# A change to a kernel

A Trainium2 kernel in Tile. Each change is traced through the code before it is run; then its result is given, and at the end why.

## The inputs

From the reference program:

~~~python
D_MODEL = 1024
BATCH = 1
SEQ = 1024
DEPTH = 1
CONV_W = D_MODEL
CONV_K = 3
M_HEADS = 8
M_V = D_MODEL
M_DV = M_V // M_HEADS
M_DK = M_DV // 2
M_QK = M_HEADS * M_DK
QK_CONV_K = 4
CHUNK = 64
P_HEADS = 8
N_KEYS = 128
N_EXPERTS = N_KEYS * N_KEYS
P_TOPK = 16
P_DQ = 256
P_DKH = P_DQ // 2
P_BLOCK = 128
EPS = 1e-6
_IN_SIZES = (CONV_W, CONV_W, CONV_W, M_QK, M_QK, M_V, M_V, M_HEADS, M_HEADS, D_MODEL, D_MODEL)
IN_WIDTH = sum(_IN_SIZES)
SPLIT_IDX = tuple(int(s) for s in np.cumsum(_IN_SIZES)[:-1])
kernel_name = "hybrid_conv_mlstm_peer_block"
_drawn_inputs = setup_inputs
def setup_inputs(seed: int = 0) -> dict:
    key = jax.random.key(seed)
    ks = jax.random.split(key, 24)
    L, D = DEPTH, D_MODEL
    def nrm(k, shape, scale):
        return jax.random.normal(k, shape, jnp.float32) * scale
    return {
        "x": nrm(ks[0], (BATCH, SEQ, D), 1.0),
        "c": nrm(ks[1], (BATCH, D), 1.0),
        "w_ada": nrm(ks[2], (L, D, 6 * D), 0.2 * D ** -0.5),
        "b_ada": nrm(ks[3], (L, 6 * D), 0.02),
        "norm1_pre": 1.0 + nrm(ks[4], (L, D), 0.05),
        "norm1_post": 1.0 + nrm(ks[5], (L, D), 0.05),
        "w_in": nrm(ks[6], (L, D, IN_WIDTH), D ** -0.5),
        "conv_a_w": nrm(ks[7], (L, CONV_K, CONV_W), CONV_K ** -0.5),
        "conv_qk_w": nrm(ks[8], (L, QK_CONV_K, 2 * M_QK), QK_CONV_K ** -0.5),
        "b_igate": nrm(ks[9], (L, M_HEADS), 0.1),
        "b_fgate": jnp.linspace(3.0, 6.0, M_HEADS, dtype=jnp.float32)[None, :] + nrm(ks[10], (L, M_HEADS), 0.1),
        "mh_norm_w": 1.0 + nrm(ks[11], (L, M_V), 0.05),
        "w_branch_a": nrm(ks[12], (L, CONV_W, D), CONV_W ** -0.5),
        "w_branch_m": nrm(ks[13], (L, M_V, D), M_V ** -0.5),
        "w_out": nrm(ks[14], (L, D, D), D ** -0.5),
        "norm2_pre": 1.0 + nrm(ks[15], (L, D), 0.05),
        "norm2_post": 1.0 + nrm(ks[16], (L, D), 0.05),
        "peer_wq": nrm(ks[17], (L, D, P_HEADS * P_DQ), D ** -0.5),
        "peer_subkeys": nrm(ks[18], (L, P_HEADS, 2, N_KEYS, P_DKH), P_DKH ** -0.5),
        "peer_u": nrm(ks[19], (L, N_EXPERTS, D), D ** -0.5),
        "peer_v": nrm(ks[20], (L, N_EXPERTS, D), D ** -0.5),
    }
def setup_inputs(seed=0):
    import zlib
    import numpy as np
    out = dict(_drawn_inputs(seed))
    spreads = {}
    factors = {'norm1_pre': 3.208,
     'norm1_post': 4.194,
     'b_igate': 200.0,
     'mh_norm_w': 7.074,
     'norm2_post': 8.0}
    for name, (base, spread) in spreads.items():
        noise = np.random.default_rng([zlib.crc32(name.encode()), seed]).standard_normal(out[name].shape)
        drawn = base * np.exp(spread * noise) if base else spread * noise
        out[name] = __import__('jax').numpy.asarray(drawn.astype(out[name].dtype))
    for name, factor in factors.items():
        out[name] = (out[name] * factor).astype(out[name].dtype)
    return out
~~~

## The kernel

This version passes the check below.

~~~python
from contextlib import ExitStack
import concourse.bass as bass
import concourse.tile as tile
from concourse import mybir
from concourse._compat import with_exitstack
F32 = mybir.dt.float32
F32R = mybir.dt.float32r
BF = mybir.dt.bfloat16
F16 = mybir.dt.float16
I32 = mybir.dt.int32
U32 = mybir.dt.uint32
U16 = mybir.dt.uint16
AF = mybir.ActivationFunctionType
OP = mybir.AluOpType
AX = mybir.AxisListType
PSUM = bass.MemoryType.PSUM
DRAM = bass.MemoryType.DRAM
T = 1024
D = 1024
ND = D // 128
TH = 512
NB = TH // 128
H = 8
DV = 128
NK = 128
TOPK = 16
EPS = 1e-6
NEG = -3.0e38
NG = 4
TD = T - 128 * NG
NBD = TD // 128
HD = 4
UGB = 5
LAG = 3
MAN = True
GSC = 4096.0
GRP = 4
RATE1 = 2.5
RATE2 = 2.6
CNT = [TOPK // (a + 1) for a in range(TOPK)]
OFF = [sum(CNT[:a]) for a in range(TOPK + 1)]
NCAND = OFF[TOPK]
DBG = {}
@with_exitstack
def block_kernel(ctx, tc, xT, cT, w_ada, b_ada, n1pre, n1post, w_in, w_if, conv_a, conv_qk, b_ig, b_fg,
                 mhw, w_a, w_m, w_out, n2pre, n2post, wq, skT, u_tab, v_tab, uT, out):
    nc = tc.nc
    V, S, G, PE = nc.vector, nc.scalar, nc.gpsimd, nc.tensor
    const = ctx.enter_context(tc.tile_pool(name="const", bufs=1))
    gp = ctx.enter_context(tc.tile_pool(name="gp", bufs=3))
    hp_ = ctx.enter_context(tc.tile_pool(name="hp", bufs=2))
    wp = ctx.enter_context(tc.tile_pool(name="wp", bufs=2))
    ps = ctx.enter_context(tc.tile_pool(name="ps", bufs=1, space=PSUM))
    dr = ctx.enter_context(tc.tile_pool(name="dr", bufs=1, space=DRAM))
    front = ExitStack()
    sp = front.enter_context(tc.tile_pool(name="sp", bufs=1))
    bigp = front.enter_context(tc.tile_pool(name="bigp", bufs=4))
    def dbg(name, ap):
        if name in DBG:
            nc.sync.dma_start(DBG[name], ap)
    def big(shape, dt, name):
        return bigp.tile(shape, dt, name=name, tag="big")
    def pj(shape=None, dt=F32):
        return ps.tile(shape or [128, TH], dt, name="pj", tag="pj", bufs=4)
    def pa(shape, dt=F32):
        return ps.tile(shape, dt, name="pa", tag="acc", bufs=2)
    def pm(shape, dt=F32):
        return ps.tile(shape, dt, name="pm", tag="pm", bufs=2)
    def col(src, n, name):
        t = const.tile([128, n], F32, name=name)
        nc.scalar.dma_start(t, src)
        return t
    ones = const.tile([128, 128], F32, name="ones")
    V.memset(ones, 1.0)
    diff = const.tile([128, 128], I32, name="diff")
    G.iota(diff, pattern=[[1, 128]], base=0, channel_multiplier=-1)
    ident = const.tile([128, 128], F32, name="ident")
    V.tensor_scalar(ident, diff, 0.0, None, op0=OP.is_equal)
    cmaskT = const.tile([128, 128], F32, name="cmaskT")
    V.tensor_scalar(cmaskT, diff, 0.0, 1.0e30, op0=OP.is_lt, op1=OP.mult)
    selh = const.tile([8, H, 64], F32, name="selh")
    V.tensor_copy(selh, ident[0:8, 0:8, None].to_broadcast([8, H, 64]))
    msk32 = const.tile([128, 32, 32], BF, name="msk32")
    G.iota(msk32, pattern=[[1, 32], [-1, 32]], base=0, channel_multiplier=0,
           allow_small_or_imprecise_dtypes=True)
    V.tensor_scalar(msk32, msk32, 0.0, None, op0=OP.is_equal)
    iota16 = const.tile([128, TOPK], BF, name="iota16")
    G.iota(iota16, pattern=[[1, TOPK]], base=0, channel_multiplier=0, allow_small_or_imprecise_dtypes=True)
    offs = const.tile([128, TOPK], BF, name="offs")
    dcnt = const.tile([128, TOPK], F32, name="dcnt")
    iota4 = const.tile([128, 128, 4], F16, name="iota4")
    G.iota(iota4, pattern=[[1, 128], [0, 4]], base=0, channel_multiplier=0, allow_small_or_imprecise_dtypes=True)
    qd = const.tile([128, 4, 32], I32, name="qd")
    G.iota(qd, pattern=[[0, 4], [1, 32]], base=128, channel_multiplier=-1)
    V.tensor_scalar(qd, qd, 31, None, op0=OP.bitwise_and)
    quad = const.tile([128, 128], F32, name="quad")
    V.tensor_scalar(quad, qd.rearrange("p a b -> p (a b)"), 0.0, None, op0=OP.is_equal)
    for a in range(TOPK):
        V.memset(offs[:, a:a + 1], float(OFF[a]))
        V.memset(dcnt[:, a:a + 1], float(128 * CNT[a - 1] if a else 0))
    c_sb = col(cT, ND, "c_sb")
    bada = col(b_ada, 48, "bada")
    n1pre_c = col(n1pre, ND, "n1pre_c")
    n1post_c = col(n1post, ND, "n1post_c")
    n2pre_c = col(n2pre, ND, "n2pre_c")
    n2post_c = col(n2post, ND, "n2post_c")
    mhw_c = col(mhw, ND, "mhw_c")
    ca_c = const.tile([128, ND, 3], F32, name="ca_c")
    nc.scalar.dma_start(ca_c, conv_a)
    cqk_c = const.tile([128, ND, 4], F32, name="cqk_c")
    nc.scalar.dma_start(cqk_c, conv_qk)
    big_c = const.tile([8, 1], F32, name="big_c")
    nc.scalar.dma_start(big_c, b_ig)
    bfg_c = const.tile([8, 1], F32, name="bfg_c")
    nc.scalar.dma_start(bfg_c, b_fg)
    mhw2 = const.tile([128, ND], F32, name="mhw2")
    V.tensor_scalar(mhw2, mhw_c, 0.5, None, op0=OP.mult)
    th = const.tile([128, ND], F32, name="cth")
    S.activation(th, c_sb, AF.Tanh, scale=0.5)
    csil = const.tile([128, ND], F32, name="csil")
    V.scalar_tensor_tensor(csil, th, 1.0, c_sb, op0=OP.add, op1=OP.mult)
    csm = const.tile([128, ND, 32], F32, name="csm")
    V.memset(csm, 0.0)
    V.tensor_scalar(csm[:, :, 0], csil, 0.5, None, op0=OP.mult)
    ada = const.tile([128, 48], F32, name="ada")
    def adaln(j0, j1):
        for j in range(j0, j1):
            w = big([128, ND, 512], F32, "wada")
            nc.sync.dma_start(w, w_ada[j])
            p = pj()
            for dc in range(ND):
                q = dc % 4
                PE.matmul(p[32 * q:32 * q + 32, :], csm[:, dc, :], w[:, dc, :], start=(dc < 4), stop=(dc >= 4),
                          tile_position=(0, 32 * q))
            r = sp.tile([128, 512], F32, name="adar", tag="t512", bufs=4)
            V.tensor_copy(r, p)
            p2 = pm([128, 4])
            for k in range(4):
                PE.matmul(p2[:, k:k + 1], r[:, 128 * k:128 * k + 128], ones[:, 0:1], start=True, stop=True)
            V.tensor_add(ada[:, 4 * j:4 * j + 4], p2, bada[:, 4 * j:4 * j + 4])
    sh1, g1, sh2, g2 = ada[:, 0:8], ada[:, 16:24], ada[:, 24:32], ada[:, 40:48]
    A1 = const.tile([128, ND], F32, name="A1")
    A2 = const.tile([128, ND], F32, name="A2")
    gw1 = const.tile([128, ND], F32, name="gw1")
    gw2 = const.tile([128, ND], F32, name="gw2")
    gw2q = const.tile([128, 256], F32, name="gw2q")
    adaln(0, 4)
    V.scalar_tensor_tensor(A1, ada[:, 8:16], 1.0, n1pre_c, op0=OP.add, op1=OP.mult)
    def diag(j, pool):
        dg = pool.tile([128, 128], F32, name="dg", tag="dg", bufs=1)
        V.tensor_scalar(dg, ident, gw2[:, j:j + 1], None, op0=OP.mult)
        return dg
    def ada_rest():
        adaln(4, 12)
        V.scalar_tensor_tensor(A2, ada[:, 32:40], 1.0, n2pre_c, op0=OP.add, op1=OP.mult)
        V.tensor_mul(gw1, g1, n1post_c)
        V.tensor_mul(gw2, g2, n2post_c)
        p = pm([128, 256])
        for j in range(ND):
            q = j // 2
            PE.matmul(p[32 * q:32 * q + 32, 128 * (j % 2):128 * (j % 2) + 128], ones[:, 0:32], diag(j, sp),
                      start=True, stop=True, tile_position=(0, 32 * q))
        V.tensor_copy(gw2q, p)
    bg, later, count = [], [], [0]
    def pump(n):
        if bg:
            bg[1] += n
            while bg and bg[1] >= 1:
                bg[1] -= 1
                if next(bg[0], None) is None:
                    bg.clear()
        count[0] += 1.0 / ND
        while later and later[0][0] <= count[0]:
            later.pop(0)[1]()
    def halves(src, fill=None):
        out_ = []
        for i in range(ND // HD):
            raw = wp.tile([128, HD, 128], F32, name="wr", tag="wr", bufs=5)
            if fill is None:
                nc.sync.dma_start(raw, src[:, HD * i:HD * i + HD, :])
            else:
                fill(raw, slice(HD * i, HD * i + HD))
            hi = wp.tile([128, HD, 128], F32R, name="wh", tag="wh", bufs=3)
            S.copy(hi, raw)
            lo = wp.tile([128, HD, 128], F32R, name="wl", tag="wl", bufs=3)
            V.tensor_sub(lo, raw, hi.bitcast(F32))
            out_.append((hi, lo))
        return out_
    def proj_w(w, x, n=TH):
        xh, xl = x
        p = pj([128, n])
        for dc in range(ND):
            wh, wl = (z[:, dc % HD, :] for z in w[dc // HD])
            PE.matmul(p, wh, xh[:, dc, :], start=(dc == 0), stop=False)
            PE.matmul(p, wh, xl[:, dc, :], start=False, stop=False)
            PE.matmul(p, wl, xh[:, dc, :], start=False, stop=(dc == ND - 1))
            pump(rate[0] / ND)
        return p
    def proj(src, x):
        return proj_w(halves(src), x)
    def rsqrt(o, s, scale, shape, tag, pool=sp):
        n = shape[0]
        m = pool.tile(shape, F32, name="rs_m", tag=tag, bufs=4 if tag == "t512" else 2)
        V.tensor_scalar(m, s, scale, EPS, op0=OP.mult, op1=OP.add)
        r = o
        S.activation(r, m, AF.Sqrt)
        V.reciprocal(r, r)
        t = pool.tile(shape, F32, name="rs_t", tag=tag, bufs=4 if tag == "t512" else 2)
        V.tensor_mul(t, r, r)
        V.tensor_mul(t, t, m)
        V.tensor_scalar(t, t, -0.5, 1.5, op0=OP.mult, op1=OP.add)
        V.tensor_mul(o, r, t)
    def rms_bcast(x):
        sq = big([128, ND, TH], F32, "sq")
        S.activation(sq, x, AF.Square)
        p = pj()
        for dc in range(ND):
            q = dc % 4
            PE.matmul(p[32 * q:32 * q + 32, :], ones[:, 0:32], sq[:, dc, :], start=(dc < 4), stop=(dc >= 4),
                      tile_position=(0, 32 * q))
        r = sp.tile([128, TH], F32, name="rstd", tag="rstd", bufs=1)
        S.copy(r, p)
        p = pj()
        PE.matmul(p, ones, r, start=True, stop=True)
        rsqrt(r, p, 1.0 / (32 * D), [128, TH], "t512")
        return r
    def norm_mod(x, A, sh, keep):
        r = rms_bcast(x)
        hi = hp_.tile([128, ND, TH], F32R, name="hhi", tag="h")
        lo = hp_.tile([128, ND, TH], F32R, name="hlo", tag="h")
        hf = big([128, ND, TH], F32, "hf") if keep else None
        for dc in range(ND):
            t = sp.tile([128, TH], F32, name="nm", tag="t512", bufs=4)
            V.scalar_tensor_tensor(t, x[:, dc, :], A[:, dc:dc + 1], r, op0=OP.mult, op1=OP.mult)
            f = hf[:, dc, :] if keep else t
            V.tensor_scalar(f, t, sh[:, dc:dc + 1], None, op0=OP.add)
            S.copy(hi[:, dc, :], f)
            V.tensor_sub(lo[:, dc, :], f, hi[:, dc, :].bitcast(F32))
        return (hi, lo), hf
    halo = const.tile([128, ND, 2], F32, name="halo")
    V.memset(halo, 0.0)
    halo_qk = const.tile([128, ND, 3], F32, name="halo_qk")
    V.memset(halo_qk, 0.0)
    m_car = const.tile([8, 1], F32, name="m_car")
    V.memset(m_car, 0.0)
    Cst = const.tile([128, H, DV + 1], F32, name="Cst")
    V.memset(Cst, 0.0)
    T_A, T_M, T_O, T_Q = w_a, w_m, w_out, wq
    x2n_d = dr.tile([T, D], F32, name="x2n_d")
    h2n_d = dr.tile([T, D], F32, name="h2n_d")
    def win(kind, j):
        base = {"c": 0, "b": 8, "x": 16, "q": 24, "k": 28, "v": 32, "o": 40, "ga": 48, "gm": 56}[kind]
        return w_in[base + j]
    def mixer(hf):
        x = big([128, ND, TH], F32, "xt")
        nc.sync.dma_start(x, xT[hf])
        h, _ = norm_mod(x, A1, sh1, False)
        qr = big([128, 8, TH], F32, "qr")
        qs = qr[:, 0:4, :]
        ipre, f, t2, b = (qr[0:8, 4 + k, :] for k in range(4))
        M = sp.tile([8, TH], F32, name="M", tag="t512", bufs=4)
        def fill(raw, sl):
            V.memset(raw, 0.0)
            nc.sync.dma_start(raw[:, :, 0:8], w_if[:, sl, 0:8])
            nc.sync.dma_start(raw[:, :, 32:40], w_if[:, sl, 8:16])
        pi = proj_w(halves(None, fill), h)
        V.tensor_scalar(ipre, pi[0:8], big_c, None, op0=OP.add)
        V.tensor_scalar(f, pi[32:40], bfg_c, None, op0=OP.add)
        S.activation(t2, f, AF.Abs)
        S.activation(t2, t2, AF.Exp, scale=-1.0)
        S.activation(t2, t2, AF.Ln, bias=1.0)
        V.scalar_tensor_tensor(f, f, 0.0, t2, op0=OP.min, op1=OP.subtract)
        chm = sp.tile([8, TH], F32, name="chm", tag="t512", bufs=4)
        V.memset(chm, 1.0)
        V.memset(chm[:, 0:TH:128], 0.0)
        V.tensor_tensor_scan(b, chm, f, 0.0, op0=OP.mult, op1=OP.add)
        a, tmp, d0 = ipre, f, t2
        V.tensor_sub(a, ipre, b)
        V.memset(d0, 0.0)
        V.tensor_copy(d0[:, 128:TH:128], b[:, 127:TH - 1:128])
        V.tensor_tensor_scan(M, d0, a, m_car, op0=OP.add, op1=OP.max)
        mp = sp.tile([8, NB], F32, name="mp")
        V.tensor_copy(mp[:, 0:1], m_car)
        V.tensor_add(mp[:, 1:NB], b[:, 127:TH - 1:128], M[:, 127:TH - 1:128])
        V.tensor_add(m_car, b[:, TH - 1:TH], M[:, TH - 1:TH])
        dec = sp.tile([8, NB], F32, name="dec")
        V.tensor_sub(dec, mp, M[:, 127:TH:128])
        S.activation(dec, dec, AF.Exp)
        r3 = lambda z: z.rearrange("p (c t) -> p c t", c=NB)
        pack = sp.tile([128, TH], F32, name="pack", tag="t512", bufs=4)
        V.memset(pack, 0.0)
        V.tensor_copy(pack[0:8], a)
        V.tensor_sub(r3(tmp), r3(a), M[:, 127:TH:128][:, :, None].to_broadcast([8, NB, 128]))
        S.activation(pack[32:40], tmp, AF.Exp)
        V.tensor_add(tmp, b, M)
        S.activation(pack[64:72], tmp, AF.Exp, scale=-1.0)
        ein = t2
        V.tensor_sub(r3(ein), mp[:, :, None].to_broadcast([8, NB, 128]), r3(M))
        S.activation(ein, ein, AF.Exp)
        Mr = b
        V.tensor_copy(Mr, M)
        pt = pj([128, NB, 128])
        for c in range(NB):
            PE.transpose(pt[:, c, :], pack[:, 128 * c:128 * c + 128], ident)
        pc = sp.tile([128, NB, 72], F32, name="pc", tag="pc", bufs=1)
        V.tensor_copy(pc, pt[:, :, 0:72])
        pd = pm([128, 4, NB])
        for hp in range(4):
            for s in range(2):
                PE.matmul(pd[64 * s:64 * s + 64, hp, :], selh[:, 2 * hp + s, :], dec, start=True, stop=True)
        decc = sp.tile([128, 4, NB], F32, name="decc", tag="decc", bufs=1)
        V.tensor_copy(decc, pd)
        qk = big([128, ND, TH], F32, "qk")
        for j in range(ND):
            p = proj(win("q", j) if j < 4 else win("k", j - 4), h)
            e = sp.tile([128, TH + 3], F32, name="cin", tag="t512", bufs=4)
            V.tensor_copy(e[:, 0:3], halo_qk[:, j, :])
            S.copy(e[:, 3:], p)
            V.tensor_copy(halo_qk[:, j, :], e[:, TH:])
            t = sp.tile([128, TH], F32, name="cacc", tag="t512", bufs=4)
            V.tensor_scalar(t, e[:, 0:TH], cqk_c[:, j, 0:1], None, op0=OP.mult)
            for k in range(1, 4):
                V.scalar_tensor_tensor(t, e[:, k:k + TH], cqk_c[:, j, k:k + 1], t, op0=OP.mult, op1=OP.add)
            S.activation(qk[:, j, :], t, AF.Tanh, scale=0.5)
            V.scalar_tensor_tensor(qk[:, j, :], qk[:, j, :], 1.0, t, op0=OP.add, op1=OP.mult)
            V.tensor_scalar(qk[:, j, :], qk[:, j, :], 0.5, None, op0=OP.mult)
            if j < 4:
                pe = pm([128, TH])
                for s in range(2):
                    PE.matmul(pe[64 * s:64 * s + 64], selh[:, 2 * j + s, :], ein, start=True, stop=True)
                V.scalar_tensor_tensor(qs[:, j, :], qk[:, j, :], 0.125, pe, op0=OP.mult, op1=OP.mult)
        v1 = big([128, NB, H, DV + 1], F32, "v1")
        V.memset(v1[:, :, :, DV:DV + 1], 1.0)
        for hd in range(H):
            p = proj(win("v", hd), h)
            t = sp.tile([128, TH], F32, name="vt", tag="t512", bufs=4)
            S.copy(t, p)
            p2 = pm([128, NB, 128])
            for c in range(NB):
                PE.transpose(p2[:, c, :], t[:, 128 * c:128 * c + 128], ident)
            V.tensor_copy(v1[:, :, hd, 0:DV], p2)
        nums = v1
        for c in range(NB):
            tsl = slice(128 * c, 128 * c + 128)
            W = sp.tile([128, H, 128], F32, name="W", tag="W", bufs=2)
            for g4 in range(2):
                p = pm([128, 4, 128])
                for k in range(4):
                    for s in range(2):
                        PE.matmul(p[64 * s:64 * s + 64, k, :], selh[:, 2 * k + g4, :], Mr[:, tsl],
                                  start=True, stop=True)
                for k in range(4):
                    hd = 2 * k + g4
                    V.scalar_tensor_tensor(W[:, 4 * g4 + k, :], p[:, k, :], pc[:, c, hd:hd + 1], cmaskT,
                                           op0=OP.subtract, op1=OP.max)
            S.activation(W, W, AF.Exp, scale=-1.0)
            for g4 in range(2):
                p = pm([128, 4, 128])
                for k in range(4):
                    o = 64 * g4
                    PE.matmul(p[:, k, :], qk[o:o + 64, 4 + k, tsl], qk[o:o + 64, k, tsl],
                              start=True, stop=True)
                V.scalar_tensor_tensor(W[:, 4 * g4:4 * g4 + 4, :], p, 0.125, W[:, 4 * g4:4 * g4 + 4, :],
                                       op0=OP.mult, op1=OP.mult)
            p = pm([128, 4, 128])
            for k in range(4):
                PE.transpose(p[:, k, :], qk[:, 4 + k, tsl], ident)
            kn = sp.tile([128, H, 64], F32, name="kn", tag="t512", bufs=4)
            V.tensor_mul(kn, p.rearrange("p k (a d) -> p (k a) d", a=2),
                         pc[:, c, 32:40][:, :, None].to_broadcast([128, H, 64]))
            pn = []
            for h0, h1 in ((0, 3), (3, 6), (6, 8)):
                p = pj([128, h1 - h0, DV + 1])
                for hd in range(h0, h1):
                    PE.matmul(p[:, hd - h0, :], W[:, 4 * (hd % 2) + hd // 2, :], v1[:, c, hd, :], start=True, stop=False)
                    PE.matmul(p[:, hd - h0, :], qs[:, hd // 2, tsl], Cst[:, hd, :],
                              start=False, stop=True)
                pn.append((h0, h1, p))
            for g2_ in range(2):
                p = pj([128, 2, DV + 1])
                for k in range(2):
                    for s in range(2):
                        hd = 4 * g2_ + 2 * k + s
                        PE.matmul(p[64 * s:64 * s + 64, k, :], kn[:, hd, :], v1[:, c, hd, :],
                                  start=True, stop=True)
                for k in range(2):
                    hp = 2 * g2_ + k
                    for s in range(2):
                        r = slice(64 * s, 64 * s + 64)
                        V.scalar_tensor_tensor(Cst[r, 2 * hp + s, :], Cst[r, 2 * hp + s, :], decc[r, hp, c:c + 1],
                                               p[r, k, :], op0=OP.mult, op1=OP.add)
            for h0, h1, p in pn:
                S.copy(nums[:, c, h0:h1, :], p)
        den = sp.tile([128, NB, H], F32, name="den", tag="den")
        S.activation(den, nums[:, :, :, DV], AF.Abs)
        V.tensor_max(den, den, pc[:, :, 64:72])
        V.reciprocal(den, den)
        ss = sp.tile([128, NB, H], F32, name="ss", tag="ss")
        for c in range(NB):
            sq = sp.tile([128, H, DV], F32, name="sqh", tag="W", bufs=2)
            V.tensor_mul(sq, nums[:, c, :, 0:DV], den[:, c, :, None].to_broadcast([128, H, DV]))
            V.tensor_copy(nums[:, c, :, 0:DV], sq)
            V.tensor_mul(sq, sq, sq)
            V.tensor_reduce(ss[:, c, :], sq, axis=AX.X, op=OP.add)
        fac = sp.tile([128, NB, H], F32, name="fac", tag="fac")
        rsqrt(fac, ss, 1.0 / DV, [128, NB, H], "rs32")
        for c in range(NB):
            V.tensor_mul(nums[:, c, :, 0:DV], nums[:, c, :, 0:DV], fac[:, c, :, None].to_broadcast([128, H, DV]))
        og = big([128, ND, TH], F32, "og")
        for j in range(ND):
            p = proj(win("o", j), h)
            S.activation(og[:, j, :], p, AF.Tanh, scale=0.5)
        ymh = big([128, ND, TH], F32R, "ymh")
        yml = big([128, ND, TH], F32R, "yml")
        for j in range(ND):
            p2 = pm([128, NB, 128])
            for c in range(NB):
                PE.transpose(p2[:, c, :], nums[:, c, j, 0:DV], ident)
            t = sp.tile([128, TH], F32, name="to", tag="t512", bufs=4)
            V.scalar_tensor_tensor(t, og[:, j, :], 1.0, p2.rearrange("p a b -> p (a b)"), op0=OP.add, op1=OP.mult)
            V.tensor_scalar(t, t, mhw2[:, j:j + 1], None, op0=OP.mult)
            S.copy(ymh[:, j, :], t)
            V.tensor_sub(yml[:, j, :], t, ymh[:, j, :].bitcast(F32))
        ym = (ymh, yml)
        if hf == 0:
            ada_rest()
        u = big([128, ND, TH], F32, "u")
        for j in range(ND):
            pg = proj(win("gm", j), h)
            t = sp.tile([128, TH], F32, name="tg2", tag="t512", bufs=4)
            S.activation(t, pg, AF.Tanh, scale=0.5)
            pa = proj(T_M[j], ym)
            V.scalar_tensor_tensor(u[:, j, :], t, 1.0, pa, op0=OP.add, op1=OP.mult)
        yah = big([128, ND, TH], F32R, "yah")
        yal = big([128, ND, TH], F32R, "yal")
        for j in range(ND):
            pcg = proj(win("c", j), h)
            e = sp.tile([128, TH + 3], F32, name="cin2", tag="t512", bufs=4)
            V.tensor_copy(e[:, 0:2], halo[:, j, :])
            S.copy(e[:, 2:TH + 2], pcg)
            px = proj(win("x", j), h)
            V.tensor_mul(e[:, 2:TH + 2], e[:, 2:TH + 2], px)
            V.tensor_copy(halo[:, j, :], e[:, TH:TH + 2])
            t = sp.tile([128, TH], F32, name="cacc2", tag="t512", bufs=4)
            V.tensor_scalar(t, e[:, 0:TH], ca_c[:, j, 0:1], None, op0=OP.mult)
            for k in range(1, 3):
                V.scalar_tensor_tensor(t, e[:, k:k + TH], ca_c[:, j, k:k + 1], t, op0=OP.mult, op1=OP.add)
            pb = proj(win("b", j), h)
            V.tensor_mul(t, t, pb)
            S.copy(yah[:, j, :], t)
            V.tensor_sub(yal[:, j, :], t, yah[:, j, :].bitcast(F32))
        ya = (yah, yal)
        for j in range(ND):
            pg = proj(win("ga", j), h)
            t = sp.tile([128, TH], F32, name="tg", tag="t512", bufs=4)
            S.activation(t, pg, AF.Tanh, scale=0.5)
            pa = proj(T_A[j], ya)
            V.scalar_tensor_tensor(t, t, 1.0, pa, op0=OP.add, op1=OP.mult)
            V.tensor_add(t, t, u[:, j, :])
            V.tensor_scalar(u[:, j, :], t, 0.5, None, op0=OP.mult)
        mxh = big([128, ND, TH], F32R, "mxh")
        mxl = big([128, ND, TH], F32R, "mxl")
        for j in range(ND):
            S.copy(mxh[:, j, :], u[:, j, :])
            V.tensor_sub(mxl[:, j, :], u[:, j, :], mxh[:, j, :].bitcast(F32))
        y = big([128, ND, TH], F32, "yT")
        for j in range(ND):
            p = proj(T_O[j], (mxh, mxl))
            S.copy(y[:, j, :], p)
        r = rms_bcast(y)
        x2 = big([128, ND, TH], F32, "x2")
        nc.sync.dma_start(x2, xT[hf])
        for j in range(ND):
            t = sp.tile([128, TH], F32, name="tx", tag="t512", bufs=4)
            V.scalar_tensor_tensor(t, y[:, j, :], gw1[:, j:j + 1], r, op0=OP.mult, op1=OP.mult)
            V.tensor_add(x2[:, j, :], x2[:, j, :], t)
        return x2
    def to_natural(src, dst, hf):
        for c in range(NB):
            n = sp.tile([128, D], F32, name="nat", tag="W", bufs=2)
            for g in range(2):
                p = pm([128, 4, 128])
                for k in range(4):
                    PE.transpose(p[:, k, :], src[:, 4 * g + k, 128 * c:128 * c + 128], ident)
                S.copy(n[:, 512 * g:512 * g + 512], p.rearrange("p a b -> p (a b)"))
            nc.sync.dma_start(dst[hf * TH + 128 * c:hf * TH + 128 * c + 128, :], n)
    def scores(h2, tv, ti):
        for j in range(2 * H):
            p = proj(T_Q[j], h2)
            q = sp.tile([128, TH], F32, name="qv", tag="t512", bufs=4)
            S.copy(q, p)
            sk = sp.tile([128, NK], F32, name="sk", tag="sk", bufs=2)
            nc.sync.dma_start(sk, skT[j])
            sc = pm([128, NB, NK])
            for c in range(NB):
                PE.matmul(sc[:, c, :], q[:, 128 * c:128 * c + 128], sk, start=True, stop=True)
            for c in range(NB):
                V.max(tv[:, c, j, 0:8], sc[:, c, :])
                V.max_index(ti[:, c, j, 0:8], tv[:, c, j, 0:8], sc[:, c, :])
                r = sp.tile([128, NK], F32, name="mr", tag="mr")
                V.match_replace(r, tv[:, c, j, 0:8], sc[:, c, :], NEG)
                V.max(tv[:, c, j, 8:16], r)
                V.max_index(ti[:, c, j, 8:16], tv[:, c, j, 8:16], r)
    def select(tv, ti, c):
        i_bf = sp.tile([128, 2 * H, TOPK], BF, name="i_bf", tag="i_bf")
        V.tensor_copy(i_bf, ti[:, c])
        s1, s2 = tv[:, c, 0::2, :], tv[:, c, 1::2, :]
        cd = sp.tile([128, H, NCAND], F32, name="cd", tag="cd")
        for a in range(8):
            V.tensor_add(cd[:, :, OFF[a]:OFF[a + 1]], s2[:, :, 0:CNT[a]],
                         s1[:, :, a:a + 1].to_broadcast([128, H, CNT[a]]))
        V.tensor_add(cd[:, :, OFF[8]:NCAND], s1[:, :, 8:16], s2[:, :, 0:1].to_broadcast([128, H, 8]))
        sv = sp.tile([128, H, TOPK], F32, name="sv", tag="sv")
        po = sp.tile([128, H, TOPK], U32, name="po", tag="po")
        for hd in range(H):
            V.max(sv[:, hd, 0:8], cd[:, hd, :])
            V.max_index(po[:, hd, 0:8], sv[:, hd, 0:8], cd[:, hd, :])
            r = sp.tile([128, NCAND], F32, name="mr2", tag="mr2")
            V.match_replace(r, sv[:, hd, 0:8], cd[:, hd, :], NEG)
            V.max(sv[:, hd, 8:16], r)
            V.max_index(po[:, hd, 8:16], sv[:, hd, 8:16], r)
        g = gp.tile([128, H, TOPK], F32, name="g", tag="g", bufs=NG)
        V.tensor_sub(g, sv, sv[:, :, 0:1].to_broadcast([128, H, TOPK]))
        S.activation(g, g, AF.Exp)
        gs = sp.tile([128, H], F32, name="gs", tag="gs")
        V.tensor_reduce(gs, g, axis=AX.X, op=OP.add)
        V.reciprocal(gs, gs)
        V.tensor_mul(g, g, gs[:, :, None].to_broadcast([128, H, TOPK]))
        N = H * TOPK
        pb = sp.tile([128, N], BF, name="pb", tag="pb")
        V.tensor_copy(pb, po.rearrange("p h k -> p (h k)"))
        pi = sp.tile([128, N], I32, name="pi", tag="pi")
        V.tensor_copy(pi, po.rearrange("p h k -> p (h k)"))
        di = sp.tile([128, H, TOPK], F32, name="di", tag="di")
        V.tensor_copy(di[:, :, 0:1], i_bf[:, 0::2, 0:1])
        V.tensor_sub(di[:, :, 1:], i_bf[:, 0::2, 1:], i_bf[:, 0::2, 0:TOPK - 1])
        V.tensor_add(di, di, dcnt[:, None, :].to_broadcast([128, H, TOPK]))
        h4 = lambda z: z.rearrange("p (h k) j -> p h k j", h=H)
        e1 = sp.tile([128, N], F32, name="e1", tag="e1")
        e2 = sp.tile([128, N], F32, name="e2", tag="e2")
        hh = N // 2
        for u in range(2):
            us, uh = slice(hh * u, hh * u + hh), slice(4 * u, 4 * u + 4)
            ge = sp.tile([128, hh, TOPK], F32, name="ge", tag="W", bufs=2)
            h4 = lambda z: z.rearrange("p (h k) j -> p h k j", h=4)
            V.tensor_tensor(ge, pb[:, us, None].to_broadcast([128, hh, TOPK]),
                            offs[:, None, :].to_broadcast([128, hh, TOPK]), op=OP.is_ge)
            V.tensor_mul(h4(ge), h4(ge), di[:, uh, None, :].to_broadcast([128, 4, TOPK, TOPK]))
            V.tensor_reduce(e2[:, us], ge, axis=AX.X, op=OP.add)
        ci = sp.tile([128, N], I32, name="ci", tag="ci")
        V.tensor_copy(ci, e2)
        c1 = sp.tile([128, N], I32, name="c1", tag="c1")
        V.tensor_scalar(c1, ci, 127, None, op0=OP.bitwise_and)
        V.tensor_copy(e1, c1)
        V.tensor_scalar(ci, ci, 7, None, op0=OP.logical_shift_right)
        bb = sp.tile([128, N], BF, name="bb", tag="bb")
        V.tensor_sub(bb, pi, ci)
        tm = sp.tile([128, N, TOPK], BF, name="tm", tag="W", bufs=2)
        V.tensor_tensor(tm, bb[:, :, None].to_broadcast([128, N, TOPK]),
                        iota16[:, None, :].to_broadcast([128, N, TOPK]), op=OP.is_equal)
        h4 = lambda z: z.rearrange("p (h k) j -> p h k j", h=H)
        V.tensor_mul(h4(tm), h4(tm), i_bf[:, 1::2, None, :].to_broadcast([128, H, TOPK, TOPK]))
        V.tensor_reduce(e2, tm, axis=AX.X, op=OP.add)
        return e1, e2, g
    class Gather:
        def __init__(self, t0, e1, e2, g):
            N = H * TOPK
            self.t0, self.g = t0, g
            ef = sp.tile([128, N], F32, name="ef", tag="ef")
            V.scalar_tensor_tensor(ef, e1, float(NK), e2, op0=OP.mult, op1=OP.add)
            self.ei = gp.tile([128, N], I32, name="ei", tag="ei", bufs=NG)
            V.tensor_copy(self.ei, ef)
            p = pm([128, 128])
            PE.transpose(p, ef, ident)
            self.eT = gp.tile([128, N], I32, name="eT", tag="eT", bufs=NG)
            V.tensor_copy(self.eT, p)
        def start(self):
            N, t0 = H * TOPK, self.t0
            self.h2n = gp.tile([128, D], F32, name="h2n", tag="h2n", bufs=1)
            nc.sync.dma_start(self.h2n, h2n_d[t0:t0 + 128, :])
            self.z = gp.tile([128, N], F32, name="z", tag="z", bufs=1)
        def weights(self):
            N = H * TOPK
            az = gp.tile([128, N], F32, name="az", tag="az", bufs=1)
            S.activation(az, self.z, AF.Gelu_apprx_tanh)
            V.tensor_mul(az, az, self.g.rearrange("p h k -> p (h k)"))
            p = pa([128, 128])
            PE.transpose(p, az, ident)
            self.aT = gp.tile([128, 128], F32, name="aT", tag="aT", bufs=2)
            V.tensor_copy(self.aT, p)
        def issue_v(self, t):
            vg = gp.tile([128, D], F32, name="vg", tag="ug", bufs=UGB)
            G.indirect_dma_start(out=vg, out_offset=None, in_=v_tab,
                                 in_offset=bass.IndirectOffsetOnAxis(ap=self.eT[:, t:t + 1], axis=0))
            return vg
        def use_v(self, t, vg):
            tau = t % 32
            if tau == 0:
                self.acc = pa([128, 256])
            if t % 16 == 0:
                self.dgm = gp.tile([128, 16, 32], F32, name="dgm", tag="dgm", bufs=1)
                V.tensor_mul(self.dgm, self.aT[:, t:t + 16, None].to_broadcast([128, 16, 32]),
                             msk32[:, tau:tau + 16, :])
            for q in range(4):
                PE.matmul(self.acc[32 * q:32 * q + 32, :], self.dgm[:, t % 16, :], vg[:, 256 * q:256 * q + 256],
                          start=(tau == 0), stop=(tau == 31), tile_position=(0, 32 * q))
            if tau == 31:
                finish_q(self.acc, self.t0 + t - 31)
        def issue_u(self, s):
            ug = gp.tile([128, D], F32, name="ug", tag="ug", bufs=UGB)
            G.indirect_dma_start(out=ug, out_offset=None, in_=u_tab,
                                 in_offset=bass.IndirectOffsetOnAxis(ap=self.ei[:, s:s + 1], axis=0))
            return ug
        def use_u(self, s, ug):
            V.tensor_tensor_reduce(out=ug, in0=ug, in1=self.h2n, scale=1.0, scalar=0.0, op0=OP.mult, op1=OP.add,
                                   accum_out=self.z[:, s:s + 1])
    def gather_stream(blocks):
        N = H * TOPK
        pend = []
        def step(use, s, tile_):
            pend.append((use, s, tile_))
            if len(pend) > LAG:
                u, a, b = pend.pop(0)
                u(a, b)
        def flush():
            while pend:
                u, a, b = pend.pop(0)
                u(a, b)
        blocks[0].start()
        for s in range(N):
            step(blocks[0].use_u, s, blocks[0].issue_u(s))
            yield 1
        flush()
        for b in range(NG):
            cur = blocks[b]
            cur.weights()
            new = blocks[b + 1] if b + 1 < NG else None
            if new:
                new.start()
            for s in range(N):
                step(cur.use_v, s, cur.issue_v(s))
                yield 1
                if new:
                    step(new.use_u, s, new.issue_u(s))
                    yield 1
            flush()
    def finish_q(y, t0):
        x2q = gp.tile([128, 256], F32, name="x2q", tag="x2q", bufs=1)
        o = gp.tile([128, 256], F32, name="oq", tag="oq", bufs=1)
        for q in range(4):
            nc.sync.dma_start(x2q[32 * q:32 * q + 32, :], x2n_d[t0:t0 + 32, 256 * q:256 * q + 256])
        sq = gp.tile([128, 1], F32, name="ssq", tag="ssq", bufs=2)
        S.activation(o, y, AF.Square, accum_out=sq)
        p = pa([128, 1])
        PE.matmul(p, quad, sq, start=True, stop=True)
        r = gp.tile([128, 1], F32, name="rf", tag="rf", bufs=2)
        rsqrt(r, p, 1.0 / D, [128, 1], "rsg", gp)
        V.scalar_tensor_tensor(o, y, r, gw2q, op0=OP.mult, op1=OP.mult)
        V.tensor_add(o, o, x2q)
        for q in range(4):
            nc.sync.dma_start(out[0, t0:t0 + 32, 256 * q:256 * q + 256], o[32 * q:32 * q + 32, :])
    NT = TD // 64
    G_d = dr.tile([NK // 2, 128, NT, 2, 64], F32, name="G_d")
    def gates_block(b, e1, e2, g):
        eT2 = sp.tile([128, 2, 128], F16, name="eT2", tag="eT2")
        for n, src in enumerate((e1, e2, g.rearrange("p h k -> p (h k)"))):
            p = pm([128, 128])
            PE.transpose(p, src, ident)
            if n < 2:
                V.tensor_copy(eT2[:, n], p)
        gT = sp.tile([128, 128], F32, name="gT", tag="gT")
        V.tensor_scalar(gT, p, GSC, None, op0=OP.mult)
        gb = sp.tile([128, 2, 128], F16, name="gb", tag="gb")
        V.tensor_copy(gb[:, 0], gT)
        V.tensor_sub(gT, gT, gb[:, 0])
        V.tensor_copy(gb[:, 1], gT)
        for q in range(2):
            st = [big([128, 64, 64], F32, "gst") for _ in range(2)]
            for t4 in range(16):
                tsl = slice(64 * q + 4 * t4, 64 * q + 4 * t4 + 4)
                oh = sp.tile([128, 4, 128, 4], F16, name="oh", tag="W", bufs=2)
                V.tensor_tensor(oh[:, 0:2], iota4[:, None, :, :].to_broadcast([128, 2, 128, 4]),
                                eT2[:, :, None, tsl].to_broadcast([128, 2, 128, 4]), op=OP.is_equal)
                V.tensor_mul(oh[:, 2:4], oh[:, 1:2].to_broadcast([128, 2, 128, 4]),
                             gb[:, :, None, tsl].to_broadcast([128, 2, 128, 4]))
                p = pj([128, 4, 128])
                for k in range(4):
                    for j in range(2):
                        PE.matmul(p[:, k, :], oh[:, 0, :, k], oh[:, 2 + j, :, k], start=(j == 0), stop=(j == 1))
                for hv in range(2):
                    S.activation(st[hv][:, :, 4 * t4:4 * t4 + 4].rearrange("p i t -> p t i"),
                                 p[:, :, 64 * hv:64 * hv + 64], AF.Copy, scale=1.0 / GSC)
            for hv in range(2):
                nc.sync.dma_start(
                    G_d[32 * hv:32 * hv + 32, :, 2 * b + q].rearrange("c p i t -> p c i t"),
                    st[hv].rearrange("p (c i) t -> p c i t", i=2))
    def dense(h2, t0, dp):
        hh, hl = (z[:, :, TH - TD:] for z in h2)
        acc = dp.tile([128, NBD, D], F32, name="dacc", bufs=1)
        vt = v_tab.rearrange("(a b) d -> b a d", b=NK)
        for g in range(NK // GRP):
            Aks, Vks = [], []
            for k in range(GRP):
                i2 = GRP * g + k
                if k % 2 == 0:
                    gt = dp.tile([128, NT, 2, 64], F32, name="gt", bufs=2)
                    nc.sync.dma_start(gt, G_d[i2 // 2])
                Vk = dp.tile([128, 2, D], F32R, name="Vk", bufs=6)
                for s in range(2):
                    ds_ = slice(512 * s, 512 * s + 512)
                    vr = wp.tile([128, 512], F32, name="vr", tag="wr", bufs=5)
                    nc.sync.dma_start(vr, vt[i2][:, ds_])
                    S.copy(Vk[:, 0, ds_], vr)
                    V.tensor_sub(Vk[:, 1, ds_], vr, Vk[:, 0, ds_].bitcast(F32))
                p = proj_w(halves(uT[i2]), (hh, hl), TD)
                a = dp.tile([128, TD], F32, name="a", bufs=3)
                S.activation(a, p, AF.Gelu_apprx_tanh)
                V.tensor_mul(a.rearrange("p (c t) -> p c t", t=64), a.rearrange("p (c t) -> p c t", t=64),
                             gt[:, :, k % 2, :])
                Ak = dp.tile([128, 2, TD], F32R, name="Ak", bufs=5)
                S.copy(Ak[:, 0, :], a)
                V.tensor_sub(Ak[:, 1, :], a, Ak[:, 0, :].bitcast(F32))
                Aks.append(Ak)
                Vks.append(Vk)
            for b in range(NBD):
                bs = slice(128 * b, 128 * b + 128)
                for s in range(2):
                    ds_ = slice(512 * s, 512 * s + 512)
                    p = pj()
                    for k in range(GRP):
                        A, Vk = Aks[k], Vks[k]
                        PE.matmul(p, A[:, 0, bs], Vk[:, 0, ds_], start=(k == 0), stop=False)
                        PE.matmul(p, A[:, 0, bs], Vk[:, 1, ds_], start=False, stop=False)
                        PE.matmul(p, A[:, 1, bs], Vk[:, 0, ds_], start=False, stop=(k == GRP - 1))
                        pump(rate[0] / ND)
                    if g == 0:
                        V.tensor_copy(acc[:, b, ds_], p)
                    else:
                        V.tensor_add(acc[:, b, ds_], acc[:, b, ds_], p)
        gw2b = dp.tile([128, D], F32, name="gw2b", tag="Vk", bufs=6)
        for s in range(2):
            p = pj()
            for k in range(4):
                PE.matmul(p[:, 128 * k:128 * k + 128], ones, diag(4 * s + k, dp), start=True, stop=True)
            S.copy(gw2b[:, 512 * s:512 * s + 512], p)
        for b in range(NBD):
            t1 = t0 + 128 * b
            x2n = gp.tile([128, D], F32, name="x2n", tag="ug", bufs=UGB)
            nc.sync.dma_start(x2n, x2n_d[t1:t1 + 128, :])
            o = gp.tile([128, D], F32, name="o", tag="ug", bufs=UGB)
            sq = dp.tile([128, 1], F32, name="ssd", tag="ssd", bufs=2)
            S.activation(o, acc[:, b, :], AF.Square, accum_out=sq)
            r = dp.tile([128, 1], F32, name="rd", tag="rd", bufs=2)
            rsqrt(r, sq, 1.0 / D, [128, 1], "rs1", dp)
            V.scalar_tensor_tensor(o, acc[:, b, :], r, gw2b, op0=OP.mult, op1=OP.mult)
            V.tensor_add(o, o, x2n)
            nc.sync.dma_start(out[0, t1:t1 + 128, :], o)
    def stage1(hf):
        x2 = mixer(hf)
        to_natural(x2, x2n_d, hf)
        h2, h2f = norm_mod(x2, A2, sh2, True)
        if hf * NB < NG:
            to_natural(h2f, h2n_d, hf)
        tv = sp.tile([128, NB, 2 * H, TOPK], F32, name="tv", tag="tv", bufs=1)
        ti = sp.tile([128, NB, 2 * H, TOPK], U16, name="ti", tag="ti", bufs=1)
        scores(h2, tv, ti)
        return h2, tv, ti
    rate = [0.0]
    h2, tv, ti = stage1(0)
    blocks = []
    def gather_of(c, tv=tv, ti=ti):
        e1, e2, g = select(tv, ti, c)
        blocks.append(Gather(128 * c, e1, e2, g))
    gather_of(0)
    later.extend((count[0] + 12 * c, lambda c=c: gather_of(c)) for c in range(1, NB))
    bg.extend([gather_stream(blocks), 0.0])
    rate[0] = RATE1
    h2, tv, ti = stage1(1)
    rate[0] = RATE2
    for b in range(NBD):
        gates_block(b, *select(tv, ti, b))
        pump(8 * RATE2)
    front.close()
    with tc.tile_pool(name="dp", bufs=1, reuse_waits="tile") as dp:
        if MAN:
            with tc.manual_schedule(engines={mybir.EngineType.PE}):
                dense(h2, 128 * NG, dp)
                pump(1 << 20)
        else:
            dense(h2, 128 * NG, dp)
            pump(1 << 20)
def host(np, inputs):
    a = {k: np.asarray(v) for k, v in inputs.items()}
    def cols(v, n):
        return np.ascontiguousarray(v.reshape(n, 128).T)
    def tiles(w, n=128):
        return np.ascontiguousarray(w.reshape(ND, 128, -1, n).transpose(2, 1, 0, 3))
    wi = a["w_in"][0]
    main = np.concatenate([wi[:, :6144], wi[:, 6160:]], axis=1)
    return {
        "xT": np.ascontiguousarray(a["x"][0].reshape(2, TH, ND, 128).transpose(0, 3, 2, 1)),
        "cT": cols(a["c"][0], ND),
        "w_ada": tiles(a["w_ada"][0], 512),
        "b_ada": cols(a["b_ada"][0], 48),
        "n1pre": cols(a["norm1_pre"][0], ND),
        "n1post": cols(a["norm1_post"][0], ND),
        "w_in": tiles(main),
        "w_if": np.ascontiguousarray(wi[:, 6144:6160].reshape(ND, 128, 16).transpose(1, 0, 2)),
        "conv_a": np.ascontiguousarray(a["conv_a_w"][0].reshape(3, ND, 128).transpose(2, 1, 0)),
        "conv_qk": np.ascontiguousarray(a["conv_qk_w"][0].reshape(4, ND, 128).transpose(2, 1, 0)),
        "b_ig": np.ascontiguousarray(a["b_igate"][0].reshape(H, 1)),
        "b_fg": np.ascontiguousarray(a["b_fgate"][0].reshape(H, 1)),
        "mhw": cols(a["mh_norm_w"][0], ND),
        "w_a": tiles(a["w_branch_a"][0]),
        "w_m": tiles(a["w_branch_m"][0]),
        "w_out": tiles(a["w_out"][0]),
        "n2pre": cols(a["norm2_pre"][0], ND),
        "n2post": cols(a["norm2_post"][0], ND),
        "wq": tiles(a["peer_wq"][0]),
        "skT": np.ascontiguousarray(a["peer_subkeys"][0].reshape(2 * H, NK, 128).transpose(0, 2, 1)),
        "u_tab": np.ascontiguousarray(a["peer_u"][0]),
        "v_tab": np.ascontiguousarray(a["peer_v"][0]),
        "uT": np.ascontiguousarray(a["peer_u"][0].reshape(NK, NK, ND, 128).transpose(1, 3, 2, 0)),
    }
def kernel(**inputs):
    import numpy as _np
    import concourse.bacc as _bacc
    import concourse.tile as _tile
    from concourse import mybir as _mybir
    from concourse.bass_utils import run_bass_kernel_spmd as _run
    nc = _bacc.Bacc("TRN2", target_bir_lowering=False, num_devices=1)
    arrays, args = {}, []
    for name, a in host(_np, inputs).items():
        arrays[f"in_{name}_dram"] = a
        args.append(nc.dram_tensor(f"in_{name}_dram", a.shape, _mybir.dt.from_np(a.dtype), kind="ExternalInput").ap())
    args.append(nc.dram_tensor("out_0_dram", (1, T, D), _mybir.dt.float32, kind="ExternalOutput").ap())
    with _tile.TileContext(nc) as tc:
        block_kernel(tc, *args)
    r = _run(nc, [arrays], core_ids=[0])
    return r.results[0]["out_0_dram"]
~~~

## The check

Each version is built for the chip and then run in the instruction-level simulator with its race detector on. The run must end, and the outputs must be finite and agree with the reference within bounds. A version can fail by a data race, a semaphore race, a deadlock, NaN or inf, wrong values, a read of memory that it has not written, or a refusal by the build. The simulator fills memory that was never written with NaN and refuses most reads of bytes that still belong to an earlier tile. Tile gives a tile its slot at its first write; tiles of one tag take their slots in the order in which the code first writes them, while other ready work may be reordered; a deadlock over slots is found when the kernel is built. The race detector takes semaphore waits and drains, with what follows from them, as order. Queue order serves between TensorE's matmuls and transposes, except in the row-tile case below; on another engine it does not order a compute instruction's write after an earlier compute instruction's read, whatever the distance. It also counts as data races, when nothing orders them, two engines on one PSUM bank and 32-partition quadrant, reads included; two matmuls from different row tiles of one tiling mode into one bank and quadrant; and two Pool instructions in which different Q7 cores both read or both write the same 16 partitions, the cores being counted from each operand's start partition. A wait on an engine's compute instruction covers its earlier compute instructions. Most reads of SBUF or PSUM bytes last written under another tensor's name are refused, padding included.

## Change 1, to the kernel above

~~~diff
--- before.py
+++ after.py
@@ -605,7 +605,7 @@
                 PE.matmul(self.acc[32 * q:32 * q + 32, :], self.dgm[:, t % 16, :], vg[:, 256 * q:256 * q + 256],
                           start=(tau == 0), stop=(tau == 31), tile_position=(0, 32 * q))
             if tau == 31:
-                finish_q(self.acc, self.t0 + t - 31)
+                return finish_q(self.acc, self.t0 + t - 31)
         def issue_u(self, s):
             ug = gp.tile([128, D], F32, name="ug", tag="ug", bufs=UGB)
             G.indirect_dma_start(out=ug, out_offset=None, in_=u_tab,
@@ -617,15 +617,18 @@
     def gather_stream(blocks):
         N = H * TOPK
         pend = []
+        def pop():
+            u, a, b = pend.pop(0)
+            r = u(a, b)
+            if r is not None:
+                pend.append((lambda *_: r(), 0, 0))
         def step(use, s, tile_):
             pend.append((use, s, tile_))
-            if len(pend) > LAG:
-                u, a, b = pend.pop(0)
-                u(a, b)
+            while len(pend) > LAG:
+                pop()
         def flush():
             while pend:
-                u, a, b = pend.pop(0)
-                u(a, b)
+                pop()
         blocks[0].start()
         for s in range(N):
             step(blocks[0].use_u, s, blocks[0].issue_u(s))
@@ -651,14 +654,16 @@
             nc.sync.dma_start(x2q[32 * q:32 * q + 32, :], x2n_d[t0:t0 + 32, 256 * q:256 * q + 256])
         sq = gp.tile([128, 1], F32, name="ssq", tag="ssq", bufs=2)
         S.activation(o, y, AF.Square, accum_out=sq)
-        p = pa([128, 1])
-        PE.matmul(p, quad, sq, start=True, stop=True)
-        r = gp.tile([128, 1], F32, name="rf", tag="rf", bufs=2)
-        rsqrt(r, p, 1.0 / D, [128, 1], "rsg", gp)
-        V.scalar_tensor_tensor(o, y, r, gw2q, op0=OP.mult, op1=OP.mult)
-        V.tensor_add(o, o, x2q)
-        for q in range(4):
-            nc.sync.dma_start(out[0, t0:t0 + 32, 256 * q:256 * q + 256], o[32 * q:32 * q + 32, :])
+        def rest():
+            p = pa([128, 1])
+            PE.matmul(p, quad, sq, start=True, stop=True)
+            r = gp.tile([128, 1], F32, name="rf", tag="rf", bufs=2)
+            rsqrt(r, p, 1.0 / D, [128, 1], "rsg", gp)
+            V.scalar_tensor_tensor(o, y, r, gw2q, op0=OP.mult, op1=OP.mult)
+            V.tensor_add(o, o, x2q)
+            for q in range(4):
+                nc.sync.dma_start(out[0, t0:t0 + 32, 256 * q:256 * q + 256], o[32 * q:32 * q + 32, :])
+        return rest
     NT = TD // 64
     G_d = dr.tile([NK // 2, 128, NT, 2, 64], F32, name="G_d")
     def gates_block(b, e1, e2, g):
@@ -698,37 +703,38 @@
         hh, hl = (z[:, :, TH - TD:] for z in h2)
         acc = dp.tile([128, NBD, D], F32, name="dacc", bufs=1)
         vt = v_tab.rearrange("(a b) d -> b a d", b=NK)
+        gts, Aks, Vks = {}, {}, {}
+        def z_chunk(i2):
+            if i2 % 2 == 0:
+                gts[0] = dp.tile([128, NT, 2, 64], F32, name="gt", bufs=2)
+                nc.sync.dma_start(gts[0], G_d[i2 // 2])
+            Vk = Vks[i2] = dp.tile([128, 2, D], F32R, name="Vk", bufs=6)
+            for s in range(2):
+                ds_ = slice(512 * s, 512 * s + 512)
+                vr = wp.tile([128, 512], F32, name="vr", tag="wr", bufs=5)
+                nc.sync.dma_start(vr, vt[i2][:, ds_])
+                S.copy(Vk[:, 0, ds_], vr)
+                V.tensor_sub(Vk[:, 1, ds_], vr, Vk[:, 0, ds_].bitcast(F32))
+            p = proj_w(halves(uT[i2]), (hh, hl), TD)
+            a = dp.tile([128, TD], F32, name="a", bufs=3)
+            S.activation(a, p, AF.Gelu_apprx_tanh)
+            V.tensor_mul(a.rearrange("p (c t) -> p c t", t=64), a.rearrange("p (c t) -> p c t", t=64),
+                         gts[0][:, :, i2 % 2, :])
+            Ak = Aks[i2] = dp.tile([128, 2, TD], F32R, name="Ak", bufs=5)
+            S.copy(Ak[:, 0, :], a)
+            V.tensor_sub(Ak[:, 1, :], a, Ak[:, 0, :].bitcast(F32))
+        z_chunk(0)
         for g in range(NK // GRP):
-            Aks, Vks = [], []
-            for k in range(GRP):
-                i2 = GRP * g + k
-                if k % 2 == 0:
-                    gt = dp.tile([128, NT, 2, 64], F32, name="gt", bufs=2)
-                    nc.sync.dma_start(gt, G_d[i2 // 2])
-                Vk = dp.tile([128, 2, D], F32R, name="Vk", bufs=6)
-                for s in range(2):
-                    ds_ = slice(512 * s, 512 * s + 512)
-                    vr = wp.tile([128, 512], F32, name="vr", tag="wr", bufs=5)
-                    nc.sync.dma_start(vr, vt[i2][:, ds_])
-                    S.copy(Vk[:, 0, ds_], vr)
-                    V.tensor_sub(Vk[:, 1, ds_], vr, Vk[:, 0, ds_].bitcast(F32))
-                p = proj_w(halves(uT[i2]), (hh, hl), TD)
-                a = dp.tile([128, TD], F32, name="a", bufs=3)
-                S.activation(a, p, AF.Gelu_apprx_tanh)
-                V.tensor_mul(a.rearrange("p (c t) -> p c t", t=64), a.rearrange("p (c t) -> p c t", t=64),
-                             gt[:, :, k % 2, :])
-                Ak = dp.tile([128, 2, TD], F32R, name="Ak", bufs=5)
-                S.copy(Ak[:, 0, :], a)
-                V.tensor_sub(Ak[:, 1, :], a, Ak[:, 0, :].bitcast(F32))
-                Aks.append(Ak)
-                Vks.append(Vk)
+            for k in range(1, GRP + 1):
+                if GRP * g + k < NK:
+                    z_chunk(GRP * g + k)
             for b in range(NBD):
                 bs = slice(128 * b, 128 * b + 128)
                 for s in range(2):
                     ds_ = slice(512 * s, 512 * s + 512)
                     p = pj()
                     for k in range(GRP):
-                        A, Vk = Aks[k], Vks[k]
+                        A, Vk = Aks[GRP * g + k], Vks[GRP * g + k]
                         PE.matmul(p, A[:, 0, bs], Vk[:, 0, ds_], start=(k == 0), stop=False)
                         PE.matmul(p, A[:, 0, bs], Vk[:, 1, ds_], start=False, stop=False)
                         PE.matmul(p, A[:, 1, bs], Vk[:, 0, ds_], start=False, stop=(k == GRP - 1))
~~~

### Trace

1. The diff in its order.
   - `use_v`: at tau 31 it now returns the value of `finish_q(self.acc, ...)`. It touches the `acc` tile (PSUM tag "acc", bufs=2).
   - `gather_stream`: a new `pop()` appends a returned callable to `pend`. `step` becomes a `while len(pend) > LAG` loop, and `flush` drains through `pop()`.
   - `finish_q`: the tail moves into a closure `rest()`. That tail is `p = pa([128, 1])`, the quad matmul, `rsqrt`, the multiply that reads `y`, the add and four output DMAs. Tags: acc, rf, rsg, oq, x2q, ssq.
   - `dense`: the chunk body becomes `z_chunk(i2)` with dictionaries `gts`, `Aks`, `Vks`. Chunk 0 runs before the loop, and each group g runs chunks 4g+1 to 4g+4 before its output matmuls. Tags: gt(2), Vk(6), a(3), Ak(5), wr, wh, wl, pj(4).
   - `dense` matmuls: `A, Vk` are indexed by `GRP * g + k`.

2. Python mechanics of `pop`. `r = u(a, b)` is local to each call, so `lambda *_: r()` holds the right closure. `use_u` ends without a return and gives None. `use_v` gives `rest` only when tau is 31. `rest()` returns None, so it is not appended again. `y`, `o`, `sq`, `x2q` and `t0` are bound per `finish_q` call. No wrong name here.

3. When does `rest` run relative to the next accumulator? Block 0 runs with `new` set, so the pushes go v0, u0, v1, u1, and so on. With LAG = 3, the push of u1 makes four entries and pops v0. In general the push of u(k+1) pops v(k).
   - Push u32: `pend` = [v31, u31, v32, u32]. v31 is popped, tau is 31, `finish_q` issues its DMAs and the Square activation and returns `rest`. `pend` = [u31, v32, u32, rest], length 4, so the `while` also pops u31, leaving [v32, u32, rest].
   - Push v33: v32 is popped. t = 32 gives tau = 0, so `self.acc = pa([128, 256])` runs and the four matmuls with `start=True` write it.
   - Push u33: u32 is popped.
   - Push v34: `rest` is popped.
   So `rest` comes after the first writes of the next accumulator.

4. Slots of tag "acc" at that point. `pa` uses `name="pa", tag="acc", bufs=2`. Call the accumulator of tokens 0 to 31 Y0, that of tokens 32 to 63 Y1, and the tile made in `rest` P.
   - Before Y0, `weights()` used one tile for the transpose of `az`, read by `V.tensor_copy(self.aT, p)`. That read depends on nothing later, so its slot comes free.
   - Y0 holds one slot. Its last reader is `V.scalar_tensor_tensor(o, y, r, gw2q, ...)`, which now stands inside `rest`.
   - Y1 takes the other slot at the matmuls of t = 32. Its writes go on to t = 63, and its readers come after that.
   - P is the third. Its first write is `PE.matmul(p, quad, sq, start=True, stop=True)`, and it needs Y0 or Y1 released.

5. Can Y0 be released before P is written? The release waits for every accessor, the multiply included. That multiply takes `r`, which `rsqrt(r, p, 1.0 / D, ...)` computes from P. So P's slot waits for Y0's release, Y0's release waits for the multiply, the multiply waits for `r`, and `r` waits for P. That is a cycle.

6. Can Y1 be released first instead? Y1's accesses include the matmuls of t = 34 to 63, issued in the code after the P matmul, then the Square and the multiply of its own `rest`. That later `rest` needs another "acc" tile whose first write comes after P's, because tiles of one tag are first written in code order. Y1 therefore cannot finish before P either.

7. Can scheduling freedom rescue it by writing P before Y1? The code writes Y1 at v32 and P two pops later, and the order of first writes within the tag is fixed. Other ready work may be reordered, but this pair may not. PE under `manual_schedule` only makes the order stricter. The old code issued P directly after Y0, with Y1 not yet written: Y0 and P filled the two slots and both came free. The move of `rest` behind v32 is what raises the need from two to three.

8. Does the case without `new` differ? In the last block the push of v34 gives [v31, v32, v33, v34]. v31 is popped, `rest` is appended, and v32 is popped at once by the `while`, so Y1 is written before P there too. The flush at t = 127 is benign: v127 is popped, and `rest` follows it with no newer accumulator. The fault still arises at t = 31, 63 and 95 of every block.

9. Is the path reached at all? `bg.extend([gather_stream(blocks), 0.0])` is pumped through projections, and finally `pump(1 << 20)` drains it, so v32 of block 0 is certainly traced. No other PSUM room exists: pj 4, acc 2 and pm 2 tiles, each padded to one bank, fill the eight banks per partition that the Trainium skill's PSUM page gives. In any case a tag has only its own bufs.

10. Other single-buffer tags of `finish_q`: `x2q` and `oq` have bufs=1, and the next `finish_q` is at t = 63, well after `rest` in code. `ssq` has two buffers and one use per 32 tokens. No extra cycle comes from these.

11. `dense` slots. In group g the chunks 4g to 4g+4 are live: five `Ak` in five slots. Chunk 4g+5 reuses the slot of chunk 4g, whose readers are group g's matmuls, issued earlier in code. For g = 0 the chunks are 0 to 4, and chunk 5 follows group 0's matmuls. For g = 15 they are 60 to 64. For g = 31 the guard `GRP * g + k < NK` admits 125, 126 and 127 and drops 128, with 124 made by group 30. `Vk` has five live in six slots, and `gw2b` on tag "Vk" follows when the old ones are read.

12. `gt` across the group border. Chunk 4g+4 is even and loads `G_d[i2 // 2]` into `gts[0]`. Chunk 4g+5 is odd and reads index 1 of that tile in the next group, with no load in between. Two slots serve this. The `a` tile is read only within its own chunk, so three slots suffice. Keys in `Aks` and `Vks` match the i2 values, and the k sum over a group is unchanged. The dense part closes as sound.

13. Weighing. The dense reordering holds its slot counts exactly. The deferral of `rest` makes Y0, Y1 and P need three slots of a two-slot PSUM tag, with P's slot depending on itself through Y0's last read. This is certain on every schedule and arises while slots are allotted, before any value is computed. The forecast is a deadlock over slots, found when the kernel is built.

Verdict before the run: it deadlocks (chance of passing: 3 in 100).

### Result

The version deadlocked.

~~~text
DeadlockException: Deadlock detected!
Tile x2q_13447 (needed by I-13449, InstDMACopy from kernel.py::654) is waiting for a slot of tag 'x2q' (without tag= or offset=, a tile's tag is its name) of pool 'gp' (bufs=1); all of that tag's slots are held by x2q_11373.
Tile h2n_17426 (needed by I-17427, InstDMACopy from kernel.py::580) is waiting for a slot of tag 'h2n' (without tag= or offset=, a tile's tag is its name) of pool 'gp' (bufs=1); all of that tag's slots are held by h2n_9893.
Tile pa_11447 (needed by I-11448, InstMatmult from kernel.py::659) is waiting for a slot of tag 'acc' of pool 'ps' (bufs=2); all of that tag's slots are held by pa_11395, pa_9961.
Tile oq_13448 (needed by I-13454, InstActivation from kernel.py::656) is waiting for a slot of tag 'oq' (without tag= or offset=, a tile's tag is its name) of pool 'gp' (bufs=1); all of that tag's slots are held by oq_11374.
Tile ug_14211 (needed by I-14214, InstDMACopy from kernel.py::611) is waiting for a slot of tag 'ug' (without tag= or offset=, a tile's tag is its name) of pool 'gp' (bufs=5); all of that tag's slots are held by vg_13379, vg_13465, vg_13548, vg_14193, vg_14206.
Tile dgm_14954 (needed by I-14955, InstTensorTensor from kernel.py::602) is waiting for a slot of tag 'dgm' (without tag= or offset=, a tile's tag is its name) of pool 'gp' (bufs=1); all of that tag's slots are held by dgm_13470.
Tile wh_16572 (needed by I-16573, InstTensorCopy from kernel.py::184) is waiting for a slot of tag 'wh' (without tag= or offset=, a tile's tag is its name) of pool 'wp' (bufs=3); all of that tag's slots are held by wh_16493, wh_16499, wh_16566.
Tile dg_31749 (needed by I-31750, InstTensorScalarPtr from kernel.py::151) is waiting for a slot of tag 'dg' (without tag= or offset=, a tile's tag is its name) of pool 'dp' (bufs=1); all of that tag's slots are held by dg_31746.
[cut]
~~~

## Trying a fix

Steps 4 and 5 found it: pa_11447, needed by I-11448 at line 659, is P, and the holders pa_9961 and pa_11395 of the two 'acc' slots are Y0 and Y1. P can leave that tag; 'pm' adds no bank and keeps the deferral.

~~~diff
--- before.py
+++ after.py
@@ -656,5 +656,5 @@
         S.activation(o, y, AF.Square, accum_out=sq)
         def rest():
-            p = pa([128, 1])
+            p = pm([128, 1])
             PE.matmul(p, quad, sq, start=True, stop=True)
             r = gp.tile([128, 1], F32, name="rf", tag="rf", bufs=2)
~~~

With P in "pm", Y0 and Y1 fill the two "acc" slots, and Y0 is released before the tile of t = 64 needs one. No "pm" tile is open across a pump, and P opens and closes inside `rest`, so two slots serve. The bank total stays eight. The new risk is that front tiles of "pm" queue behind P, which needs only earlier code. A second fault hidden in the regrouped dense part remains possible, though its slot counts hold. Chance of passing: 90 in 100.

The patched version passed the check.

The run confirms that with P in "pm" the kernel builds and passes the check; the patched version was not run on a chip. It cures the fault: the deferral of `rest` and the `dense` reordering stay whole. What it gives up is the separation of the stream's tail from the front's transposes and score tiles, which now take turns with P for two "pm" slots. The pass covers both parts of the change together, neither alone.

## Why change 1 failed

The deciding rule is the check's: a slot is taken at first write, and within a tag first writes keep code order. In the passing kernel `p` was written straight after its accumulator and before the next one, so the two "acc" slots sufficed. The x2q, oq, dgm and ug lines of the message are likely consequences of the blocked `rest()`.

On a chip. The build stops while the instructions are being ordered, so no program exists and nothing reaches a chip.

The trace in hindsight. Steps 3 to 5 decided it, with step 6 closing the other slot. Step 6 gives "the matmuls of t = 34 to 63, issued in the code after the P matmul". With `new` set that is true but leaves out t = 33: pushing v34 pops `rest` and leaves [v33, u33, v34], so t = 33 to 63 follow it. For the last block the range is false by one: v37 pops `rest` there, after v34, so only t = 35 to 63 follow. The cycle stands either way. The result settles that the deferral breaks tag "acc". The patched version keeps the `dense` reordering of steps 11 and 12, so its slot counts held in that run.

To carry over. When the tail of a software-pipelined stage is deferred, replay the queue by hand and count the tiles of each tag live at the tail's first write, including the next stage's tile that is now written before it. If the tail allocates from the same tag as the tile it must still read, compare that count with `bufs`.
